# A change to a kernel

A Trainium2 kernel in raw Bass. Each change is traced through the code before it is run; then its result is given, and at the end why.

## The inputs

From the reference program:

~~~python
D_MODEL = 1024
BATCH = 1
SEQ = 256
DEPTH = 2
N_EVEN = (DEPTH + 1) // 2
N_ODD = DEPTH // 2
GROUP_WIDTH = D_MODEL // 2
RET_HEADS = 4
RET_HEAD_DIM = GROUP_WIDTH // RET_HEADS
RET_W = RET_HEADS * RET_HEAD_DIM
RET_THETA = 10000.0
DIFF_HEADS = 4
DIFF_HEAD_DIM = GROUP_WIDTH // (2 * DIFF_HEADS)
DIFF_V_DIM = 2 * DIFF_HEAD_DIM
DIFF_QK_W = 2 * DIFF_HEADS * DIFF_HEAD_DIM
DIFF_V_W = DIFF_HEADS * DIFF_V_DIM
ROPE_THETA = 500000.0
DIFF_ROT_DIM = DIFF_HEAD_DIM // 4
MLA_HEADS = 4
MLA_Q_RANK = 256
MLA_KV_RANK = 128
MLA_NOPE = 64
MLA_ROPE = 32
MLA_V = GROUP_WIDTH // MLA_HEADS
GLA_HEADS = 4
GLA_K_DIM = GROUP_WIDTH // 2 // GLA_HEADS
GLA_V_DIM = GROUP_WIDTH // GLA_HEADS
GLA_K_W = GLA_HEADS * GLA_K_DIM
GLA_V_W = GLA_HEADS * GLA_V_DIM
GLA_GATE_RANK = 16
GLA_TAU = 16.0
CHUNK = 64
Q_BLOCK = 128
N_GROUPS = 4
EXPERTS_PER_GROUP = 8
N_EXPERTS = N_GROUPS * EXPERTS_PER_GROUP
TOP_K_IN_GROUP = 2
D_EXPERT = 512
MOE_BLOCK = 128
ALPHA = (2.0 * DEPTH) ** 0.25
def setup_inputs(seed=0):
    out = dict(first_inputs(seed))
    for name, value in second_inputs(seed + 1).items():
        if name != "x":
            out[name + "_2"] = value
    return out
def setup_inputs(seed=0):
    import zlib
    import numpy as np
    out = dict(_drawn_inputs(seed))
    spreads = {}
    factors = {'ev_lk1': 6.237,
     'ev_lq2': 6.317,
     'ev_lk2': 2.933,
     'ev_subln': 8.0,
     'od_q_norm': 8.0,
     'od_w_uq': 3.669,
     'od_kv_norm': 8.0,
     'od_gla_w2_f': 4.565,
     'od_gla_w2_b': 4.024,
     'od_gla_norm': 8.0,
     'moe_b_grp': 8.0,
     'moe_b_exp': 8.0,
     'pool_scale_2': 8.0,
     'hgrn_norm_g_2': 8.0}
    for name, (base, spread) in spreads.items():
        noise = np.random.default_rng([zlib.crc32(name.encode()), seed]).standard_normal(out[name].shape)
        drawn = base * np.exp(spread * noise) if base else spread * noise
        out[name] = __import__('jax').numpy.asarray(drawn.astype(out[name].dtype))
    for name, factor in factors.items():
        out[name] = (out[name] * factor).astype(out[name].dtype)
    return out
~~~

## The kernel

This version passes the check below. Parts that the changes do not touch are left out, as marked.

~~~python
from contextlib import ExitStack
import concourse.bass as bass
import numpy as np
from concourse import mybir
F32 = mybir.dt.float32
I32 = mybir.dt.int32
U8 = mybir.dt.uint8
ALU = mybir.AluOpType
ACT = mybir.ActivationFunctionType
AXX = mybir.AxisListType.X
P = 128
T = 256
NB = T // P
D = 1024
KT = D // P
BANK = 512
HEADS = 4
HD = 128
DIFF_D = 64
MLA_NOPE, MLA_ROPE, MLA_QR, MLA_KVR = 64, 32, 256, 128
MLA_QD = MLA_NOPE + MLA_ROPE
# ... lines 22 to 31 left out
LN_EPS = 1e-5
RMS_EPS = 1e-6
# ... lines 34 to 54 left out
def constant_tables():
# ... lines 56 to 67 left out
    at = slice(MLA_NOPE, MLA_QD)
# ... lines 69 to 75 left out
    cols, at = {}, 0
# ... lines 77 to 79 left out
    return np.concatenate(list(parts.values()), axis=1), cols
# ... lines 81 to 103 left out
class Step:
    def __init__(self, sem, count):
        self.sem, self.count = sem, count
class Queue:
    def __init__(self, sem):
        self.sem, self.count, self.met, self.items = sem, 0, {}, []
    def wait(self, step):
        if self.met.get(id(step.sem), 0) < step.count:
            self.met[id(step.sem)] = step.count
            self.items.append(("wait", step.sem, step.count))
    def do(self, emit, after=(), chain=True):
        for step in after:
            self.wait(step)
        if chain and self.count:
            self.wait(Step(self.sem, self.count))
        self.count += 1
        self.items.append(("run", emit, self.sem, 1))
        return Step(self.sem, self.count)
    def dma(self, out, in_, sem, count, after=()):
        for step in after:
            self.wait(step)
        self.items.append(("run", lambda e: e.dma_start(out, in_), sem, 16))
        return Step(sem, count)
    def play(self, engine):
        for kind, what, *rest in self.items:
            if kind == "wait":
# ... lines 130 to 133 left out
class Tiles:
    pass
class Bank:
    def __init__(self, tile):
        self.tile, self.free = tile, []
class Banks:
    def __init__(self, banks):
        self.banks, self.n = banks, 0
    def take(self):
        self.n += 1
        return self.banks[(self.n - 1) % len(self.banks)]
class Ring:
    def __init__(self, slots, sems, plan, queue):
        self.slots, self.sems, self.plan, self.queue = slots, sems, plan, queue
        self.asked, self.loaded, self.released = 0, 0, [None] * len(plan)
    def next(self, key):
        n = self.asked
        self.asked += 1
        assert self.plan[n][0] == key, (self.plan[n][0], key)
        src = self.plan[n][1]
        a, b = src.shape[1:]
        k = n % len(self.slots)
        view = self.slots[k][:, 0:a * b].rearrange("p (a b) -> p a b", a=a)
        return n, view, Step(self.sems[k], 16 * (n // len(self.slots) + 1))
    def release(self, n, step):
        self.released[n] = step
    def load(self):
        k = len(self.slots)
        while self.loaded < len(self.plan):
# ... lines 163 to 167 left out
            dst = self.slots[n % k][:, 0:a * b].rearrange("p (a b) -> p a b", a=a)
            self.queue.dma(dst, src, self.sems[n % k], 16 * (n // k + 1), after=[self.released[n - k]] if n >= k else [])
            self.loaded += 1
class Engines:
    def __init__(self, new_sem, name):
        self.sems = []
        def sem(what):
            self.sems.append(new_sem(f"{name}_{what}"))
            return self.sems[-1]
        self.sem = sem
        self.pe, self.act, self.dve, self.pool, self.sp = (Queue(sem(w)) for w in ("pe_done", "act_done", "dve_done", "pool_done", "sp_done"))
# ... lines 179 to 187 left out
class Arena:
    def __init__(self, tile, words):
        self.tile, self.words, self.at = tile, words, 0
    def restart(self):
        self.at = 0
    def take(self, *shape):
        n = int(np.prod(shape))
        assert self.at + n <= self.words, (self.at, n, self.words)
        v = self.tile[:, self.at:self.at + n]
        self.at += n
        if len(shape) == 2:
            v = v.rearrange("p (a b) -> p a b", a=shape[0])
# ... lines 200 to 205 stand in the diff
            for i, (lhs, rhs) in enumerate(parts):
                ins = e.matmul(out, lhs, rhs, start=i == 0, stop=i == len(parts) - 1)
        return ins
    return q.pe.do(emit, after=list(bank.free) + list(after), chain=False)
def transposes(q, bank, ident, pairs, after=()):
# ... lines 211 to 214 left out
    return q.pe.do(emit, after=list(bank.free) + list(after), chain=False)
# ... lines 216 to 219 left out
def rows(w, k=KT):
    return w.rearrange("(p k) n -> p k n", k=k)
def tiled_rows(w):
    return w.rearrange("(k p) n -> p k n", p=P)
def moe_plan(A, layer):
    out = []
    for g in range(N_EXPERTS // PAIR):
        for name, per in (("gate", KT // 2), ("up", KT // 2), ("down", FT_E // 2)):
            w = A["moe_w_" + name]
            for half in range(2):
                for j in range(PAIR):
                    k = KT if name != "down" else FT_E
                    src = rows(w[layer, PAIR * g + j], k)[:, half * per:(half + 1) * per, :]
# ... lines 233 to 239 stand in the diff
        plan.append((("od_in", c), rows(A["od_w_in"][0])[:, :, a:b]))
    plan += [(("od_out", c), tiled_rows(A["od_w_out"][0])[:, :, 256 * c:256 * c + 256]) for c in range(4)]
    plan += moe_plan(A, 1)
    for layer in range(DEPTH):
        plan += ffn_plan(A, layer, 1)
        plan += [(("in2", c), rows(A["w_in_2"][layer])[:, :, 256 * c:256 * c + 256]) for c in range(10)]
        plan += [(("out2", c), tiled_rows(A["w_out_2"][layer])[:, :, 256 * c:256 * c + 256]) for c in range(4)]
# ... lines 247 to 262 left out
def to_feature_major(k, q, after_block):
    done = []
    for tb in range(NB):
        for half in range(2):
# ... lines 267 to 270 left out
            dst = k.xT[:, 4 * half:4 * half + 4, tb * P:(tb + 1) * P]
# ... lines 272 to 279 left out
def load_norm(k, q, n):
    sem, free = k.norm_sem[n % 2], k.norm_free[n % 2]
    for i, row in enumerate(k.norm_rows[n]):
        q.pool.dma(k.norm_gb[n % 2][:, i, :], row.partition_broadcast(P), sem, 32 * (n // 2 + 1), after=free)
def layer_norm(k, q, after_block):
# ... lines 285 to 287 left out
    gb_here = Step(k.norm_sem[n % 2], 32 * (n // 2 + 1))
    block_done = []
    for tb in range(NB):
# ... lines 291 to 293 left out
        q.dve.do(lambda e, tb=tb: e.bn_aggr(k.mv[:, tb, :], k.bn[:, tb, :]))
        var = q.dve.do(lambda e, tb=tb: e.tensor_scalar(k.ve[:, tb:tb + 1], k.mv[:, tb, 1:2], LN_EPS, None, ALU.add))
        rstd = q.pool.do(lambda e, tb=tb: e.tensor_tensor(k.rstd[:, tb:tb + 1], k.ve[:, tb:tb + 1], k.neg_half[:, 0:1], ALU.pow),
                         after=[var])
        q.dve.do(lambda e, tb=tb: e.tensor_scalar(k.x_tok[:, tb, :], k.acc[:, tb, :], k.mv[:, tb, 0:1], k.rstd[:, tb:tb + 1],
                                                  ALU.subtract, ALU.mult), after=[rstd] + k.x_free)
        q.dve.do(lambda e, tb=tb: e.tensor_tensor(k.x_tok[:, tb, :], k.x_tok[:, tb, :], gb[:, 0, :], ALU.mult), after=[gb_here])
        block_done.append(q.dve.do(lambda e, tb=tb: e.tensor_tensor(k.x_tok[:, tb, :], k.x_tok[:, tb, :], gb[:, 1, :], ALU.add)))
# ... lines 302 to 307 left out
def project(k, q, key, parts):
    n, w, here = k.ring.next(key)
    bank = k.banks.take()
    groups = []
    for kind, c0, c1, *at in parts:
        if kind == "tok":
            for tb in range(NB):
                out = bank.tile[:, at[0] + tb * (c1 - c0):at[0] + (tb + 1) * (c1 - c0)]
                groups.append((out, [(k.xT[:, i, tb * P:(tb + 1) * P], w[:, i, c0:c1]) for i in range(KT)]))
        else:
            out = bank.tile[at[0]:at[0] + c1 - c0, at[1]:at[1] + T]
            groups.append((out, [(w[:, i, c0:c1], k.xT[:, i, :]) for i in range(KT)]))
    step = product(q, bank, groups, after=[here] + k.xT_ready)
    k.ring.release(n, step)
    return bank, step
FEAT2 = [("feat", 0, 128, 0, 0), ("feat", 128, 256, 0, T)]
TOK = [("tok", 0, 256, 0)]
def evacuate(k, q, bank, step, dst, src=None, scale=None, func=None, engine="act"):
    src = bank.tile[:, :] if src is None else src
    if func is None:
        func = ACT.Copy
    if engine == "act":
        got = q.act.do(lambda e, src=src, func=func: e.activation(dst, src, func, scale=1.0 if scale is None else scale), after=[step], chain=False)
    elif scale is None:
        got = q.dve.do(lambda e, src=src: e.tensor_copy(dst, src), after=[step], chain=False)
    else:
        got = q.dve.do(lambda e, src=src: e.tensor_scalar(dst, src, scale, None, ALU.mult), after=[step], chain=False)
    bank.free = [got]
    return got
def token_major(k, q, key, dst, func=None):
    bank, step = project(k, q, key, TOK)
    return evacuate(k, q, bank, step, dst, bank.tile[:, :].rearrange("p (a b) -> p a b", a=NB), func=func)
def rotate(k, q, raw, out, cos, sin, swap, after, at=slice(0, P)):
    bank = k.banks.take()
    view = bank.tile[at, :].rearrange("p (a b) -> p a b", a=2)
    swapped = product(q, bank, [(view[:, i, :], [(swap, raw[:, i, :])]) for i in range(2)], after=after)
    q.dve.do(lambda e: e.tensor_tensor(out, raw, mid_bcast(cos, 2), ALU.mult), after=after)
    tmp = k.rot_tmp[at, :].rearrange("p (a b) -> p a b", a=2)
    got = q.dve.do(lambda e: e.tensor_tensor(tmp, view, mid_bcast(sin, 2), ALU.mult), after=[swapped])
    bank.free = [got]
    return q.dve.do(lambda e: e.tensor_tensor(out, out, tmp, ALU.add))
def out_projection(k, q, name, mix_ready):
    done = []
    for c in range(4):
        n, w, here = k.ring.next((name, c))
        bank = k.banks.take()
        view = bank.tile[:, :].rearrange("p (a b) -> p a b", a=NB)
        groups = [(view[:, tb, :], [(k.mixT[:, i, tb * P:(tb + 1) * P], w[:, i, :]) for i in range(KT)]) for tb in range(NB)]
        step = product(q, bank, groups, after=[here] + mix_ready)
        k.ring.release(n, step)
        cols = slice(256 * c, 256 * c + 256)
        got = q.dve.do(lambda e, cols=cols, view=view: e.scalar_tensor_tensor(
            out=k.acc[:, :, cols], in0=k.x_tok[:, :, cols], scalar=ALPHA, in1=view, op0=ALU.mult, op1=ALU.add),
            after=[step] + k.x_ready, chain=False)
        bank.free = [got]
        done.append(got)
    return [done, done]
def mix_transposes(k, q, src, base, after):
    done = []
    for half in range(2):
        bank = k.banks.take()
        view = bank.tile[:, :].rearrange("p (i t) -> p i t", i=2)
        pairs = [(view[:, i, tb * P:(tb + 1) * P], src[:, tb, (2 * half + i) * P:(2 * half + i + 1) * P])
                 for i in range(2) for tb in range(NB)]
        step = transposes(q, bank, k.ident, pairs, after=after)
        dst = k.mixT[:, base + 2 * half:base + 2 * half + 2, :]
        done.append(evacuate(k, q, bank, step, dst, view, engine="act" if half else "dve"))
    return done
def sums_of_squares(k, q, banks, steps, groups, width, out):
    for b, (bank, step) in enumerate(zip(banks, steps)):
        for g in range(groups):
            got = q.act.do(lambda e, bank=bank, b=b, g=g: e.activation(
                k.junk[:, 0:width], bank[:, g * width:(g + 1) * width], ACT.Square,
                accum_out=out[:, b * groups + g:b * groups + g + 1]), after=[step])
    return got
# ... lines 383 to 474 stand in the diff
        s = q.dve.do(lambda e, i=i: e.tensor_reduce(lam[:, i:i + 1], k.lqk[:, 2 * i, :], AXX, ALU.add))
    s = q.act.do(lambda e: e.activation(lam[:, 0:2], lam[:, 0:2], ACT.Exp), after=[s])
# ... lines 477 to 516 stand in the diff
    step = transposes(q, bank, k.ident, [(view[:, kb, b * P:(b + 1) * P], p[:, b, kb * P:(kb + 1) * P])
                                         for kb in range(NB) for b in range(NB)], after=[p_ready])
    for s in pt_free:
        q.act.wait(s)
    got = evacuate(k, q, bank, step, pt, view)
    out = []
    for tb in range(NB):
# ... lines 524 to 530 stand in the diff
    flat = lambda a: a.rearrange("p a b -> p (a b)")
    refs = k.refs
    if forward:
        got = q.dve.do(lambda e: e.tensor_tensor_scan(flat(b), k.tab("scan")[:, 0:n * T], flat(la), 0.0, ALU.mult, ALU.add), after=ready)
        tot = b[:, :, CHUNK - 1::CHUNK]
    else:
        q.dve.do(lambda e: e.tensor_tensor(flat(f)[:, 1:n * T], flat(la)[:, 0:n * T - 1], k.tab("scan")[:, 1:n * T], ALU.mult), after=ready)
        q.dve.do(lambda e: e.memset(flat(f)[:, 0:1], 0.0))
        q.dve.do(lambda e: e.tensor_tensor_scan(flat(b), k.tab("scan")[:, 0:n * T], flat(f), 0.0, ALU.mult, ALU.add))
        got = q.dve.do(lambda e: e.tensor_tensor(refs[:, 3, 0:n, :], b[:, :, CHUNK - 1::CHUNK], la[:, :, CHUNK - 1::CHUNK], ALU.add))
        tot = refs[:, 3, 0:n, :]
    q.dve.do(lambda e: e.memset(refs[:, 0:2, :, :], 0.0))
    q.dve.do(lambda e, tot=tot: e.tensor_copy(refs[:, 0, 0:n, 0::2], tot[:, :, 0::2]))
    q.dve.do(lambda e, tot=tot: e.tensor_copy(refs[:, 1, 0:n, 1:2], tot[:, :, 1:2]))
    q.dve.do(lambda e, tot=tot: e.tensor_tensor(refs[:, 1, 0:n, 0:1], tot[:, :, 0:1], tot[:, :, 1:2], ALU.add))
    q.dve.do(lambda e, tot=tot: e.tensor_scalar(refs[:, 1, 0:n, 3:4], tot[:, :, 2:3], -1.0, None, ALU.mult))
    mask_base = 0 if forward else len(LEVELS)
    work_free = []
    for m in (8,) + LEVELS:
# ... lines 550 to 553 left out
        else:
            at = size // 2 - (1 if forward else 0)
# ... lines 556 to 558 left out
        q.dve.do(lambda e, fv=fv, bv=bv, mid=mid, width=width: e.tensor_tensor(fv, bv, bcast(mid, width), ALU.subtract))
        d = q.dve.do(lambda e: e.scalar_tensor_tensor(out=flat(f), in0=flat(f), scalar=-1.0, in1=flat(f), op0=ALU.mult, op1=ALU.min))
        ex = q.act.do(lambda e: e.activation(flat(f), flat(f), ACT.Exp), after=[d])
# ... lines 562 to 564 left out
        for side in range(2):
            bank = k.banks_b.take()
            if m == 8:
                sb, tb = (0, 1) if forward else (1, 0)
# ... lines 569 to 589 left out
    if forward:
        for side in range(2):
# ... lines 592 to 594 left out
            for i in range(2):
                r, j = heads_on(side, i)
                for blk in range(NB):
                    ts = slice(blk * P, (blk + 1) * P)
                    groups.append((view[:, 2 * i + blk, :], [(kT[r, j, ts], qT[r, j, ts])]))
            step = product(q, bank, groups, after=ready)
            mask = k.masks[:, 2 * len(LEVELS), :]
            got = q.dve.do(lambda e, side=side, view=view, mask=mask: e.copy_predicated(diag[:, side, :, :], mid_bcast(mask, 4), view),
                           after=[step])
            bank.free = [got]
# ... lines 605 to 611 stand in the diff
        for side in range(2):
            for i in range(2):
                h = head_of(side, i)
                vs = slice(h * HD, (h + 1) * HD)
                parts = [(diag[:, side, 2 * i + tb, :], v[:, tb, vs])]
                if crosses[tb] is not None:
                    parts.append((crosses[tb][:, side, i, :], v[:, 1 - tb, vs]))
                groups.append((o_banks[tb].tile[:, vs], parts))
        steps.append(product(q, o_banks[tb], groups, after=ready))
    return o_banks, steps
def gated_rms(k, q, o_banks, steps, gain, gate, gate_ready, y):
    ss = sums_of_squares(k, q, [b.tile for b in o_banks], steps, HEADS, HD, k.hrs)
    rs = rms_scale(k, q, k.hrs, 8, HD, RMS_EPS, ss)
    for tb in range(NB):
# ... lines 626 to 630 left out
        o_banks[tb].free = [got]
# ... lines 632 to 636 left out
def mla_gla_mixer(k, q):
    A = k.arena
# ... lines 639 to 644 left out
    e1, pt = A.take(NB, T), A.take(NB, T)
    tmp = A.take(HEADS, T)
    lr_at = A.words - 2 * T
    A.at = lr_at
    lr = A.take(2, T)
    bank, step = project(k, q, ("od_in", 0), TOK)
# ... lines 651 to 653 left out
    rs = rms_scale(k, q, k.hrs, 2, MLA_QR, RMS_EPS, sq)
    rk = rms_scale(k, q, k.hrs[:, 8:10], 2, MLA_KVR, RMS_EPS, sk)
    for b in range(NB):
        a = q.dve.do(lambda e, b=b, bank=bank: e.tensor_scalar(cq[:, b, :], bank.tile[:, b * 256:(b + 1) * 256], k.hrs[:, b:b + 1], None, ALU.mult), after=[rs])
    bank.free = [a]
# ... lines 659 to 663 left out
    bank2.free = [kr]
    tb_bank = k.banks.take()
    view = tb_bank.tile[:, :].rearrange("p (a b) -> p a b", a=2)
    step = transposes(q, tb_bank, k.ident, [(view[:, j, b * P:(b + 1) * P], cq[:, b, j * P:(j + 1) * P]) for j in range(2) for b in range(NB)], after=[a])
    for j in range(2):
        cq_done = q.dve.do(lambda e, j=j, view=view: e.tensor_scalar(cqT[:, j, :], view[:, j, :], k.q_norm[:, j:j + 1], None, ALU.mult), after=[step, k.params])
    tb_bank.free = [cq_done]
    tb2 = k.banks.take()
    step = transposes(q, tb2, k.ident, [(tb2.tile[:, b * P:(b + 1) * P], ckv[:, b, :]) for b in range(NB)], after=[c])
    ckv_done = q.dve.do(lambda e: e.tensor_scalar(ckvT[:, 0, :], tb2.tile[:, 0:T], k.kv_norm[:, 0:1], None, ALU.mult), after=[step])
    tb2.free = [ckv_done]
    for pair in range(2):
        bank = k.banks.take()
        groups = [(bank.tile[0:MLA_QD, i * T:(i + 1) * T],
                   [(k.w_uq[:, j, (2 * pair + i) * MLA_QD:(2 * pair + i + 1) * MLA_QD], cqT[:, j, :]) for j in range(2)]) for i in range(2)]
        step = product(q, bank, groups, after=[cq_done, k.params])
        src = bank.tile[0:MLA_QD, :].rearrange("p (a b) -> p a b", a=2)
        q_raw = evacuate(k, q, bank, step, qh[0:MLA_QD, 2 * pair:2 * pair + 2, :], src)
        bank = k.banks.take()
        groups = [(bank.tile[0:MLA_NOPE, i * T:(i + 1) * T], [(k.w_ukv[:, (2 * pair + i) * 192:(2 * pair + i) * 192 + MLA_NOPE], ckvT[:, 0, :])])
                  for i in range(2)]
        step = product(q, bank, groups, after=[ckv_done])
        src = bank.tile[0:MLA_NOPE, :].rearrange("p (a b) -> p a b", a=2)
        k_raw = evacuate(k, q, bank, step, kh[0:MLA_NOPE, 2 * pair:2 * pair + 2, :], src)
        bank = k.banks.take()
# ... lines 689 to 691 left out
        step = product(q, bank, groups, after=[ckv_done])
        v_done = evacuate(k, q, bank, step, v[:, :, 256 * pair:256 * pair + 256], bank.tile[:, :].rearrange("p (a b) -> p a b", a=2), engine="dve")
    cos, sin, swap = (k.tab(n)[ropes, :] for n in ("mla_cos", "mla_sin", "mla_swap"))
    for pair in range(2):
        part = qh[ropes, 2 * pair:2 * pair + 2, :]
        bank = k.banks.take()
        view = bank.tile[ropes, :].rearrange("p (a b) -> p a b", a=2)
        step = product(q, bank, [(view[:, i, :], [(swap, part[:, i, :])]) for i in range(2)], after=[q_raw])
        t2 = k.rot_tmp[ropes, :].rearrange("p (a b) -> p a b", a=2)
        g = q.dve.do(lambda e, view=view, t2=t2: e.tensor_tensor(t2, view, mid_bcast(sin, 2), ALU.mult), after=[step])
        bank.free = [g]
        q.dve.do(lambda e, part=part: e.tensor_tensor(part, part, mid_bcast(cos, 2), ALU.mult))
        q_done = q.dve.do(lambda e, part=part, t2=t2: e.tensor_tensor(part, part, t2, ALU.add))
    bank = k.banks.take()
    step = product(q, bank, [(bank.tile[ropes, 0:T], [(swap, kr_raw[:, 0, :])])], after=[kr])
    g = q.dve.do(lambda e, bank=bank: e.tensor_tensor(k.rot_tmp[ropes, 0:T], bank.tile[ropes, 0:T], sin, ALU.mult), after=[step])
    bank.free = [g]
    q.dve.do(lambda e: e.tensor_tensor(kr_raw[:, 0, :], kr_raw[:, 0, :], cos, ALU.mult))
# ... lines 710 to 716 stand in the diff
        for i in range(2):
            h = 2 * pair + i
            bank = k.banks_b.take()
# ... lines 720 to 726 stand in the diff
            bank = k.banks_b.take()
# ... lines 728 to 734 stand in the diff
            step = product(q, out_bank, [(out_bank.tile[:, i * T:(i + 1) * T],
                                          [(v[:, kb, h * HD:(h + 1) * HD], pt[:, kb, :]) for kb in range(NB)])], after=[got, v_done])
            pt_free = [step]
        mixed.append(evacuate(k, q, out_bank, step, k.mixT[:, 2 * pair:2 * pair + 2, :], out_bank.tile[:, :].rearrange("p (a b) -> p a b", a=2)))
    A.restart()
    v, gate = A.take(NB, 512), A.take(NB, 512)
# ... lines 741 to 747 left out
    for s in pt_free + [mixed[-1], p]:
        q.act.wait(s)
        q.dve.wait(s)
    q_ready = []
    bank, step = project(k, q, ("od_in", 3), FEAT2)
    q_ready.append(evacuate(k, q, bank, step, gq, bank.tile[:, :].rearrange("p (a b) -> p a b", a=2), scale=64 ** -0.5))
    bank, step = project(k, q, ("od_in", 4), FEAT2)
# ... lines 755 to 763 left out
        bank = k.banks.take()
        view = bank.tile[:, :].rearrange("p (a b) -> p a b", a=2)
        step = product(q, bank, [(view[:, j, :], [(k.gla_w2[0:GATE_RANK, way, j * P:(j + 1) * P], lr[0:GATE_RANK, way, :])]) for j in range(2)],
                       after=[lr_done, k.params])
        for j in range(2):
            z = q.dve.do(lambda e, way=way, j=j, view=view: e.tensor_scalar(zt[:, j, :], view[:, j, :], k.gla_b[:, way, j:j + 1], None, ALU.add), after=[step])
        bank.free = [z]
        ln = log_sigmoid(k, q, zt, la[way], [z])
        q.dve.do(lambda e, way=way: e.scalar_tensor_tensor(out=la[way], in0=zt, scalar=0.0, in1=la[way], op0=ALU.min, op1=ALU.subtract), after=[ln])
        steps.append(q.dve.do(lambda e, way=way: e.tensor_scalar(la[way], la[way], 1.0 / GLA_TAU, None, ALU.mult)))
    k.work_free = []
    for way, cross in enumerate((cross_f, cross_b)):
        for s in k.work_free:
            q.dve.wait(s)
        done = decayed_scores(k, q, la[way], gq, gk, rows_of, diag, cross, q_ready + [steps[way]], way == 0, [clear], work)
    o_banks, o_steps = decayed_values(k, q, diag, (cross_b, cross_f), lambda side, i: 2 * i + side, v, done + [v_done])
    got = gated_rms(k, q, o_banks, o_steps, k.gla_norm[:, :], gate, g_done, y)
    return out_projection(k, q, "od_out", mixed + mix_transposes(k, q, y, 4, [got]))
def pool_hgrn_mixer(k, q, layer):
    A = k.arena
    A.restart()
    y = k.acc
    gate, v = A.take(NB, 512), A.take(NB, 512)
# ... lines 787 to 792 left out
        bank, step = project(k, q, ("in2", c), [("tok", 0, 256, 0)])
# ... lines 794 to 808 left out
    la_done = q.dve.do(lambda e: e.scalar_tensor_tensor(out=la, in0=f, scalar=0.0, in1=la, op0=ALU.min, op1=ALU.subtract))
    if layer == 1:
# ... lines 811 to 822 left out
        la_done = q.dve.do(lambda e: e.tensor_tensor(la, la, work[1], ALU.add), after=[d])
# ... lines 824 to 826 left out
    mixed = []
    for half in range(2):
# ... lines 829 to 836 left out
        for i in range(2):
            g = 2 * half + i
            got = q.act.do(lambda e, g=g, i=i, bank=bank: e.activation(k.mixT[:, g, :], bank.tile[:, i * T:(i + 1) * T], ACT.Copy,
                                                                       scale=k.pool_scale[:, layer, g:g + 1]), after=[step])
        bank.free = [got]
        mixed.append(got)
    q.dve.wait(mixed[-1])
    done = decayed_scores(k, q, la, qT, kT, rows_of, diag, cross, [q_done, kk, la_done], True, [clear], work)
    o_banks, o_steps = decayed_values(k, q, diag, (None, cross), lambda side, i: 2 * side + i, v, done + [v_done])
    got = gated_rms(k, q, o_banks, o_steps, k.hgrn_g[:, layer, :], gate, g_done, y)
    return out_projection(k, q, "out2", mixed + mix_transposes(k, q, y, 4, [got]))
def ffn(k, q):
# ... lines 849 to 889 left out
    done = [[], []]
# ... lines 891 to 901 left out
def route(k, q, layer):
    R = k.route
# ... lines 904 to 923 left out
    ex = q.act.do(lambda e: e.activation(R.gl, R.gl, ACT.Exp), after=[d])
# ... lines 925 to 964 left out
def experts(k, q, buf, ring, ready):
# ... lines 966 to 971 left out
    def select(g):
# ... lines 973 to 979 left out
        sel_step[g] = Step(q.dve.sem, q.dve.count)
# ... lines 981 to 985 left out
    def gather(g):
        i = g % 2
        got = []
        for half in range(2):
# ... lines 990 to 993 left out
            if g >= 2:
                (q.act if half == 0 else q.dve).wait(gate_step[g - 2])
# ... lines 996 to 999 left out
        if g >= 3:
            q.act.wait(comb[g - 3])
        wT_step[g] = (step, evacuate(k, q, bank, step, buf.sel_wT[g % 3], bank.tile[:, 0:T]))
    def paired(bank_of, name, g, halves, per, lhs, n_cols, after):
        for half in range(halves):
# ... lines 1005 to 1013 left out
            free = [s for b in bank_of for s in b.free] if half == 0 else []
# ... lines 1015 to 1033 left out
    for g in range(n_pairs):
# ... lines 1035 to 1042 left out
        if g:
            q.dve.wait(comb_hT)
# ... lines 1045 to 1052 left out
        if g:
            q.act.wait(down_step)
# ... lines 1055 to 1059 left out
        for n in range(2):
            eng = q.act if n == 0 else q.dve
            if g >= 2:
                eng.wait(comb[g - 2])
            y_step[g].append(evacuate(k, q, y_banks[n], down_step, buf.y[i][:, BANK * n:BANK * n + BANK], engine="act" if n == 0 else "dve"))
    return combine(n_pairs - 1)
def moe(k, q, layer, nc, new_sem, A):
# ... lines 1067 to 1070 left out
    last = experts(k, q, buf, k.ring, [routed, base])
    q.play(nc, [k.ring])
    most_value = nc.values_load(k.most[0:1, 0:1], min_val=0, max_val=T)
    with nc.If(most_value > CAP):
        with nc.Fori(1, (most_value + (CAP - 1)) // CAP):
            over = Engines(new_sem, f"over{layer}")
            ring_sems = [over.sem("slot0"), over.sem("slot1")]
# ... lines 1078 to 1091 left out
def build(nc, A, out, taps=None):
    table, cols = constant_tables()
    with ExitStack() as ctx:
        ctx.enter_context(nc.allow_non_contiguous_dma("small parameters"))
        def sb(name, shape, dt=F32):
            return ctx.enter_context(nc.sbuf_tensor(name, shape, dt))
# ... lines 1098 to 1102 left out
        k.ident = k.tab("ident")
        k.neg_half = k.tab("neg_half")
        k.masks = sb("level_masks", [P, 2 * len(LEVELS) + 1, P], U8)
        k.x_tok, k.acc = sb("x_tok", [P, NB, D]), sb("acc", [P, NB, D])
        k.xT, k.mixT = sb("xT", [P, KT, T]), sb("mixT", [P, KT, T])
        k.norm_gb = [sb(f"norm_gb{i}", [P, 2, D]) for i in range(2)]
# ... lines 1109 to 1115 stand in the diff
        k.rank, k.gate_w = (sb(name, [P, NB, N_EXPERTS])[:, :, :] for name in ("rank", "gate_w"))
        k.most = sb("most", [1, 1], I32)
        R = k.route = Tiles()
        R.gl, R.goh = (sb(name, [P, NB, N_GROUPS])[:, :, :] for name in ("group_logits", "group_hot"))
        R.el, R.oh1, R.oh2, R.hot = (sb(name, [P, NB, N_EXPERTS])[:, :, :] for name in ("expert_logits", "first_hot", "second_hot", "chosen_hot"))
        R.gmax, R.m1, R.m2, R.top = (sb(name, [P, NB])[:, :] for name in ("group_max", "first_max", "second_max", "place"))
        k.ret_decay, k.neg_rate = sb("ret_decay", [P, 2 * HEADS]), sb("neg_rate", [P, 2 * HEADS])
        k.lqk, k.lam = sb("lqk", [P, 4, DIFF_D]), sb("lam", [P, 4])
# ... lines 1124 to 1130 left out
        k.w_exp = [sb(f"w_exp{i}", [P, KT, N_EXPERTS]) for i in range(DEPTH)]
        k.b_grp, k.b_exp = sb("b_grp", [P, DEPTH, N_GROUPS]), sb("b_exp", [P, DEPTH, N_EXPERTS])
        slots = [sb(f"ring{i}", [P, SLOT]) for i in range(RING)]
        k.pool_or_distance = sb("wide_tables", [P, NB * 4 * T])
        k.distance = k.pool_or_distance[:, 0:2 * NB * T].rearrange("p (w s t) -> p w s t", w=2, s=NB)
        k.pool_mat = k.pool_or_distance[:, :].rearrange("p (s g t) -> p s g t", s=NB, g=4)
# ... lines 1137 to 1143 stand in the diff
        k.norm_sem = [new_sem("norm_a_loaded"), new_sem("norm_b_loaded")]
        k.norm_free, k.norm_no = [[], []], 0
        k.norm_rows = []
        for layer in range(DEPTH):
            k.norm_rows += [(A["ln1_g"][layer], A["ln1_b"][layer]), (A["ln2_g"][layer], A["ln2_b"][layer])]
        for layer in range(DEPTH):
# ... lines 1150 to 1156 left out
        k.distance_here = q.act.dma(k.pool_or_distance[:, 0:2 * NB * T], A["distance"], wide_sem, 16)
# ... lines 1158 to 1184 left out
        for dst, src in small:
            q.act.dma(dst, src, par_sem, 16 * len(small))
        k.params = Step(par_sem, 16 * len(small))
        load_norm(k, q, 0)
        load_norm(k, q, 1)
        for queue in (q.pe, q.dve, q.act, q.pool):
            queue.wait(tab_here)
# ... lines 1192 to 1194 left out
        def tap(name):
            if taps is not None and name in taps:
                s = q.act.dma(taps[name].rearrange("(b p) d -> p b d", p=P), k.x_tok[:, :, :], out_sem, 16 * (tap.n + 1), after=k.x_ready)
                tap.n += 1
                q.act.wait(s)
# ... lines 1200 to 1208 left out
        k.pool_here = q.act.dma(k.pool_or_distance[:, :], A["pool_mat"], wide_sem, 32, after=[Step(q.dve.sem, q.dve.count)])
# ... lines 1210 to 1217 left out
        q.act.wait(stored)
# ... lines 1219 to 1242 left out
~~~

## The check

Each version is built for the chip and then run in the instruction-level simulator with its race detector on. The run must end, and the outputs must be finite and agree with the reference within bounds. A version can fail by a data race, a semaphore race, a deadlock, NaN or inf, wrong values, a read of memory that it has not written, or a refusal by the build. The simulator fills memory that was never written with NaN and refuses most reads of bytes that still belong to an earlier tile. The race detector takes semaphore waits and drains, with what follows from them, as order. Queue order serves between TensorE's matmuls and transposes, except in the row-tile case below; on another engine it does not order a compute instruction's write after an earlier compute instruction's read, whatever the distance. It also counts as data races, when nothing orders them, two engines on one PSUM bank and 32-partition quadrant, reads included; two matmuls from different row tiles of one tiling mode into one bank and quadrant; and two Pool instructions in which different Q7 cores both read or both write the same 16 partitions, the cores being counted from each operand's start partition. A wait on an engine's compute instruction covers its earlier compute instructions. Most reads of SBUF or PSUM bytes last written under another tensor's name are refused, padding included.

## Change 1, to the kernel above

~~~diff
--- before.py
+++ after.py
@@ -200,6 +200,14 @@
         elif len(shape) == 3:
             v = v.rearrange("p (a b c) -> p a b c", a=shape[0], b=shape[1])
         return v
+def interleave(*streams):
+    streams = list(streams)
+    while streams:
+        for s in list(streams):
+            try:
+                next(s)
+            except StopIteration:
+                streams.remove(s)
 def product(q, bank, groups, after=()):
     def emit(e):
         for out, parts in groups:
@@ -233,7 +241,7 @@
                     out.append(((name, g, half, j), src))
     return out
 def weight_plan(A):
-    plan = [(("ev_in", c), rows(A["ev_w_in"][0])[:, :, 256 * c:256 * c + 256]) for c in range(14)]
+    plan = [(("ev_in", c), rows(A["ev_w_in"][0])[:, :, 256 * c:256 * c + 256]) for c in (8, 9, 10, 11, 12, 13, 0, 1, 2, 3, 4, 5, 6, 7)]
     plan += [(("ev_out", c), tiled_rows(A["ev_w_out"][0])[:, :, 256 * c:256 * c + 256]) for c in range(4)]
     plan += moe_plan(A, 0)
     for c, (a, b) in enumerate(OD_COLUMNS):
@@ -383,92 +391,86 @@
 def rms_scale(k, q, sums, n, width, eps, after):
     a = q.dve.do(lambda e: e.tensor_scalar(sums[:, 0:n], sums[:, 0:n], 1.0 / width, eps, ALU.mult, ALU.add), after=[after])
     return q.pool.do(lambda e: e.tensor_tensor(sums[:, 0:n], sums[:, 0:n], k.neg_half[:, 0:n], ALU.pow), after=[a])
-def softmax_rows(k, q, bank, step, e_out, scale, tag):
+def softmax_rows(k, q, bank, step, e_out, scale, tag, free):
     view = bank.tile[:, :].rearrange("p (a b) -> p a b", a=NB)
-    q.dve.do(lambda e: e.tensor_reduce(tag[:, 0:2], view, AXX, ALU.max), after=[step] + k.soft_free)
+    q.dve.do(lambda e: e.tensor_reduce(tag[:, 0:2], view, AXX, ALU.max), after=[step])
     neg = q.dve.do(lambda e: e.tensor_scalar(tag[:, 2:4], tag[:, 0:2], -scale, None, ALU.mult))
     for b in range(NB):
         got = q.act.do(lambda e, b=b: e.activation(e_out[:, b, :], view[:, b, :], ACT.Exp, bias=tag[:, 2 + b:3 + b], scale=scale,
-                                                   accum_out=tag[:, 4 + b:5 + b]), after=[neg] + k.soft_free)
+                                                   accum_out=tag[:, 4 + b:5 + b]), after=[neg] + free)
     bank.free = [got]
     return got
+def rotated(k, q, c0, dst, which, raw, got):
+    for pair in range(2):
+        bank, step = project(k, q, ("ev_in", c0 + pair), FEAT2)
+        for s in got.raw_free:
+            q.act.wait(s)
+        here = evacuate(k, q, bank, step, raw, bank.tile[:, :].rearrange("p (a b) -> p a b", a=2))
+        yield
+        done = rotate(k, q, raw, dst[:, 2 * pair:2 * pair + 2, :], k.tab(which + "_cos"), k.tab(which + "_sin"),
+                      k.tab(which + "_swap"), [here])
+        got.raw_free = [done]
+        got.last = done
+        yield
+def diff_heads(k, q, heads, b, dq, dk, dv, ready, lam_ready, o_banks, o_steps):
+    scale = DIFF_D ** -0.5
+    for h in heads:
+        ex = []
+        for m, e_out in enumerate((b.e1, b.e2)):
+            r = slice(m * DIFF_D, (m + 1) * DIFF_D)
+            bank = k.banks_b.take()
+            view = bank.tile[:, :].rearrange("p (a b) -> p a b", a=NB)
+            step = product(q, bank, [(view[:, i, :], [(dq[r, h, i * P:(i + 1) * P], dk[r, h, :])]) for i in range(NB)], after=ready)
+            ex.append(softmax_rows(k, q, bank, step, e_out, scale, b.tags[:, m, :], b.free))
+        yield
+        tags = b.tags
+        q.dve.do(lambda e, tags=tags: e.reciprocal(tags[:, :, 6:8], tags[:, :, 4:6]), after=ex)
+        q.dve.do(lambda e, tags=tags: e.tensor_scalar(tags[:, 1, 6:8], tags[:, 1, 6:8], k.lam[:, 2:3], None, ALU.mult), after=[lam_ready])
+        for i in range(NB):
+            q.dve.do(lambda e, i=i, tags=tags: e.tensor_scalar(b.e2[:, i, :], b.e2[:, i, :], tags[:, 1, 6 + i:7 + i], None, ALU.mult))
+            p = q.dve.do(lambda e, i=i, tags=tags: e.scalar_tensor_tensor(out=b.e1[:, i, :], in0=b.e1[:, i, :], scalar=tags[:, 0, 6 + i:7 + i],
+                                                               in1=b.e2[:, i, :], op0=ALU.mult, op1=ALU.add))
+        yield
+        turned, o_steps[h] = probabilities_times_v(k, q, b.e1, b.pt, p, b.pt_free, dv, h, ready[-1], o_banks)
+        b.pt_free = [o_steps[h][1]]
+        b.free = [turned, p]
+        yield
+def retention_heads(k, q, heads, b, rq, rk, rv, ready, rates, o_banks, o_steps):
+    for h in heads:
+        decay, scores = b.e2, b.e1
+        q.dve.do(lambda e, h=h, decay=decay: e.tensor_scalar(decay, k.distance[:, 0, :, :], k.neg_rate[:, h:h + 1], None, ALU.mult),
+                 after=[rates, k.distance_here] + b.free)
+        arg = q.dve.do(lambda e, h=h, decay=decay: e.scalar_tensor_tensor(out=decay, in0=k.distance[:, 1, :, :], scalar=k.neg_rate[:, HEADS + h:HEADS + h + 1],
+                                                             in1=decay, op0=ALU.mult, op1=ALU.add))
+        dec = q.act.do(lambda e, decay=decay: e.activation(decay, decay, ACT.Exp), after=[arg])
+        yield
+        bank = k.banks_b.take()
+        view = bank.tile[:, :].rearrange("p (a b) -> p a b", a=NB)
+        step = product(q, bank, [(view[:, sb, :], [(rk[:, h, sb * P:(sb + 1) * P], rq[:, h, :])]) for sb in range(NB)], after=ready)
+        got = q.dve.do(lambda e, scores=scores, view=view, decay=decay: e.scalar_tensor_tensor(out=scores, in0=view, scalar=HD ** -0.5, in1=decay, op0=ALU.mult, op1=ALU.mult),
+                       after=[step, dec])
+        bank.free = [got]
+        yield
+        o_steps[h] = [product(q, o_banks[tb], [(o_banks[tb].tile[:, h * HD:(h + 1) * HD],
+                                                [(scores[:, sb, tb * P:(tb + 1) * P], rv[:, sb, h * HD:(h + 1) * HD]) for sb in range(NB)])],
+                              after=[got]) for tb in range(NB)]
+        b.free = [o_steps[h][1]]
+        yield
 def retention_diff_mixer(k, q):
     A = k.arena
     A.restart()
-    qk_raw, qk = A.take(2, T), {}
-    for name in ("rq", "rk"):
-        qk[name] = A.take(HEADS, T)
-    v, gate = A.take(NB, 512), A.take(NB, 512)
-    decay, scores = A.take(NB, T), A.take(NB, T)
-    raw_free = []
-    def rotated(c0, name, which):
-        nonlocal raw_free
-        for pair in range(2):
-            bank, step = project(k, q, ("ev_in", c0 + pair), FEAT2)
-            q.act.wait(step)
-            for s in raw_free:
-                q.act.wait(s)
-            got = evacuate(k, q, bank, step, qk_raw, bank.tile[:, :].rearrange("p (a b) -> p a b", a=2))
-            done = rotate(k, q, qk_raw, qk[name][:, 2 * pair:2 * pair + 2, :], k.tab(which + "_cos"), k.tab(which + "_sin"),
-                          k.tab(which + "_swap"), [got])
-            raw_free = [done]
-        return done
-    q.act.do(lambda e: e.activation(k.neg_rate[:, :], k.ret_decay[:, :], ACT.Exp), after=[k.params])
-    rates = q.dve.do(lambda e: e.tensor_scalar(k.neg_rate[:, :], k.neg_rate[:, :], -1.0, None, ALU.mult),
-                     after=[Step(q.act.sem, q.act.count)])
-    rq = rotated(0, "rq", "ret")
-    rk = rotated(2, "rk", "ret")
-    for c in range(2):
-        rv = token_major(k, q, ("ev_in", 4 + c), v[:, :, 256 * c:256 * c + 256])
-    for c in range(2):
-        rg = token_major(k, q, ("ev_in", 6 + c), gate[:, :, 256 * c:256 * c + 256], func=ACT.Silu)
-    o_banks = [k.banks.take() for _ in range(NB)]
-    o_step = [None] * NB
-    scores_free = []
-    for h in range(HEADS):
-        q.dve.do(lambda e, h=h: e.tensor_scalar(decay, k.distance[:, 0, :, :], k.neg_rate[:, h:h + 1], None, ALU.mult),
-                 after=[rates, k.distance_here])
-        arg = q.dve.do(lambda e, h=h: e.scalar_tensor_tensor(out=decay, in0=k.distance[:, 1, :, :], scalar=k.neg_rate[:, HEADS + h:HEADS + h + 1],
-                                                             in1=decay, op0=ALU.mult, op1=ALU.add))
-        dec = q.act.do(lambda e: e.activation(decay, decay, ACT.Exp), after=[arg])
-        bank = k.banks_b.take()
-        view = bank.tile[:, :].rearrange("p (a b) -> p a b", a=NB)
-        step = product(q, bank, [(view[:, sb, :], [(qk["rk"][:, h, sb * P:(sb + 1) * P], qk["rq"][:, h, :])]) for sb in range(NB)],
-                       after=[rq, rk])
-        got = q.dve.do(lambda e, view=view: e.scalar_tensor_tensor(out=scores, in0=view, scalar=HD ** -0.5, in1=decay,
-                                                                   op0=ALU.mult, op1=ALU.mult), after=[step, dec] + scores_free)
-        bank.free = [got]
-        for tb in range(NB):
-            out = o_banks[tb].tile[:, h * HD:(h + 1) * HD]
-            o_step[tb] = product(q, o_banks[tb], [(out, [(scores[:, sb, tb * P:(tb + 1) * P], v[:, sb, h * HD:(h + 1) * HD])
-                                                        for sb in range(NB)])], after=[got, rv])
-        scores_free = [o_step[1]]
     y = k.acc
-    for tb in range(NB):
-        for h in range(HEADS):
-            i = tb * HEADS + h
-            q.dve.do(lambda e, tb=tb, h=h, i=i, o_banks=o_banks: e.bn_stats(k.hbn[:, i, :], o_banks[tb].tile[:, h * HD:(h + 1) * HD]), after=[o_step[tb]])
-            q.dve.do(lambda e, i=i: e.bn_aggr(k.hmv[:, i, :], k.hbn[:, i, :]))
-    var = q.dve.do(lambda e: e.tensor_scalar(k.hrs[:, 0:8], k.hmv[:, :, 1], LN_EPS, None, ALU.add))
-    rs = q.pool.do(lambda e: e.tensor_tensor(k.hrs[:, 0:8], k.hrs[:, 0:8], k.neg_half[:, 0:8], ALU.pow), after=[var])
-    for tb in range(NB):
-        for h in range(HEADS):
-            i = tb * HEADS + h
-            got = q.dve.do(lambda e, tb=tb, h=h, i=i, o_banks=o_banks: e.tensor_scalar(
-                y[:, tb, h * HD:(h + 1) * HD], o_banks[tb].tile[:, h * HD:(h + 1) * HD], k.hmv[:, i, 0:1], k.hrs[:, i:i + 1],
-                ALU.subtract, ALU.mult), after=[rs])
-        o_banks[tb].free = [got]
-    got = q.dve.do(lambda e: e.tensor_tensor(y[:, :, 0:512], y[:, :, 0:512], gate, ALU.mult), after=[rg])
-    mix_a = mix_transposes(k, q, y, 0, [got])
-    A.at = qk_words = 2 * T
-    for name in ("dq", "dk"):
-        qk[name] = A.take(HEADS, T)
-    dv = A.take(NB, 512)
-    e1, e2, pt = A.take(NB, T), A.take(NB, T), A.take(NB, T)
-    dq = rotated(8, "dq", "dif")
-    dk = rotated(10, "dk", "dif")
-    for c in range(2):
-        vr = token_major(k, q, ("ev_in", 12 + c), dv[:, :, 256 * c:256 * c + 256])
+    raw = A.take(2, T)
+    dq, dk, rq, rk = (A.take(HEADS, T) for _ in range(4))
+    dv, rv, gate = (A.take(NB, 512) for _ in range(3))
+    bufs = []
+    for i in range(2):
+        b = Tiles()
+        b.e1, b.e2, b.pt = A.take(NB, T), A.take(NB, T), A.take(NB, T)
+        b.tags, b.free, b.pt_free = k.tags[:, 2 * i:2 * i + 2, :], [], []
+        bufs.append(b)
+    a = q.act.do(lambda e: e.activation(k.neg_rate[:, :], k.ret_decay[:, :], ACT.Exp), after=[k.params])
+    rates = q.dve.do(lambda e: e.tensor_scalar(k.neg_rate[:, :], k.neg_rate[:, :], -1.0, None, ALU.mult), after=[a])
     lam = k.lam
     for i in range(2):
         q.dve.do(lambda e, i=i: e.tensor_tensor(k.lqk[:, 2 * i, :], k.lqk[:, 2 * i, :], k.lqk[:, 2 * i + 1, :], ALU.mult), after=[k.params])
@@ -477,40 +479,66 @@
     q.dve.do(lambda e: e.tensor_tensor(lam[:, 2:3], lam[:, 1:2], lam[:, 0:1], ALU.subtract), after=[s])
     neg_lam = q.dve.do(lambda e: e.tensor_scalar(lam[:, 2:3], lam[:, 2:3], -LAM_INIT, None, ALU.add))
     q.dve.do(lambda e: e.tensor_scalar(k.subln[:, :], k.subln[:, :], 1.0 - LAM_INIT, None, ALU.mult), after=[k.params])
-    o_banks = [k.banks.take() for _ in range(NB)]
-    k.soft_free = []
-    pt_free = []
-    scale = DIFF_D ** -0.5
-    tags = k.tags
-    for h in range(HEADS):
-        ex = []
-        for m, e_out in enumerate((e1, e2)):
-            r = slice(m * DIFF_D, (m + 1) * DIFF_D)
-            bank = k.banks_b.take()
-            view = bank.tile[:, :].rearrange("p (a b) -> p a b", a=NB)
-            step = product(q, bank, [(view[:, b, :], [(qk["dq"][r, h, b * P:(b + 1) * P], qk["dk"][r, h, :])]) for b in range(NB)],
-                           after=[dq, dk])
-            ex.append(softmax_rows(k, q, bank, step, e_out, scale, tags[:, m, :]))
-        q.dve.do(lambda e: e.reciprocal(tags[:, :, 6:8], tags[:, :, 4:6]), after=ex)
-        q.dve.do(lambda e: e.tensor_scalar(tags[:, 1, 6:8], tags[:, 1, 6:8], lam[:, 2:3], None, ALU.mult), after=[neg_lam])
-        for b in range(NB):
-            q.dve.do(lambda e, b=b: e.tensor_scalar(e2[:, b, :], e2[:, b, :], tags[:, 1, 6 + b:7 + b], None, ALU.mult))
-            p = q.dve.do(lambda e, b=b: e.scalar_tensor_tensor(out=e1[:, b, :], in0=e1[:, b, :], scalar=tags[:, 0, 6 + b:7 + b],
-                                                               in1=e2[:, b, :], op0=ALU.mult, op1=ALU.add))
-        o_step = probabilities_times_v(k, q, e1, pt, p, pt_free, dv, h, vr, o_banks)
-        pt_free = [o_step[1]]
-        k.soft_free = [o_step[1]]
-    ss = sums_of_squares(k, q, [b.tile for b in o_banks], o_step, HEADS, HD, k.hrs)
+    got = Tiles()
+    got.raw_free = []
+    interleave(rotated(k, q, 8, dq, "dif", raw, got))
+    dq_done = got.last
+    interleave(rotated(k, q, 10, dk, "dif", raw, got))
+    dk_done = got.last
+    for c in range(2):
+        dv_done = token_major(k, q, ("ev_in", 12 + c), dv[:, :, 256 * c:256 * c + 256])
+    def retention_projections():
+        yield from rotated(k, q, 0, rq, "ret", raw, got)
+        got.rq = got.last
+        yield from rotated(k, q, 2, rk, "ret", raw, got)
+        got.rk = got.last
+        for c in range(2):
+            got.rv = token_major(k, q, ("ev_in", 4 + c), rv[:, :, 256 * c:256 * c + 256])
+            yield
+        for c in range(2):
+            got.gate = token_major(k, q, ("ev_in", 6 + c), gate[:, :, 256 * c:256 * c + 256], func=ACT.Silu)
+            yield
+    o_banks, o_steps = [k.banks_o.take() for _ in range(NB)], [None] * HEADS
+    ready = [dq_done, dk_done, dv_done]
+    interleave(*[diff_heads(k, q, (2 * i, 2 * i + 1), bufs[i], dq, dk, dv, ready, neg_lam, o_banks, o_steps) for i in range(2)],
+               retention_projections())
+    last = [o_steps[3][tb] for tb in range(NB)]
+    ss = sums_of_squares(k, q, [b.tile for b in o_banks], last, HEADS, HD, k.hrs)
     rs = rms_scale(k, q, k.hrs, 8, HD, RMS_EPS, ss)
     for tb in range(NB):
         for h in range(HEADS):
             i = tb * HEADS + h
-            got = q.dve.do(lambda e, tb=tb, h=h, i=i, o_banks=o_banks: e.scalar_tensor_tensor(
+            done = q.dve.do(lambda e, tb=tb, h=h, i=i, o_banks=o_banks: e.scalar_tensor_tensor(
                 out=y[:, tb, 512 + h * HD:512 + (h + 1) * HD], in0=o_banks[tb].tile[:, h * HD:(h + 1) * HD], scalar=k.hrs[:, i:i + 1],
-                in1=k.subln[:, :], op0=ALU.mult, op1=ALU.mult), after=[rs])
-        o_banks[tb].free = [got]
-    mix_b = mix_transposes(k, q, y[:, :, 512:1024], 4, [got])
-    return out_projection(k, q, "ev_out", mix_a + mix_b)
+                in1=k.subln[:, :], op0=ALU.mult, op1=ALU.mult), after=[rs], chain=h == 0)
+        o_banks[tb].free = [done]
+    o_banks, o_steps = [k.banks_o.take() for _ in range(NB)], [None] * HEADS
+    mixed = []
+    def diff_out():
+        yield
+        yield
+        mixed.extend(mix_transposes(k, q, y[:, :, 512:1024], 4, [done]))
+    ready = [got.rq, got.rk, got.rv]
+    interleave(*[retention_heads(k, q, (2 * i, 2 * i + 1), bufs[i], rq, rk, rv, ready, rates, o_banks, o_steps) for i in range(2)], diff_out())
+    for tb in range(NB):
+        for h in range(HEADS):
+            i = tb * HEADS + h
+            q.dve.do(lambda e, tb=tb, h=h, i=i, o_banks=o_banks: e.bn_stats(k.hbn[:, i, :], o_banks[tb].tile[:, h * HD:(h + 1) * HD]), after=[o_steps[3][tb]],
+                     chain=False)
+        for h in range(HEADS):
+            i = tb * HEADS + h
+            q.dve.do(lambda e, i=i: e.bn_aggr(k.hmv[:, i, :], k.hbn[:, i, :]), chain=h == 0)
+    var = q.dve.do(lambda e: e.tensor_scalar(k.hrs[:, 0:8], k.hmv[:, :, 1], LN_EPS, None, ALU.add))
+    rs = q.pool.do(lambda e: e.tensor_tensor(k.hrs[:, 0:8], k.hrs[:, 0:8], k.neg_half[:, 0:8], ALU.pow), after=[var])
+    for tb in range(NB):
+        for h in range(HEADS):
+            i = tb * HEADS + h
+            done = q.dve.do(lambda e, tb=tb, h=h, i=i, o_banks=o_banks: e.tensor_scalar(
+                y[:, tb, h * HD:(h + 1) * HD], o_banks[tb].tile[:, h * HD:(h + 1) * HD], k.hmv[:, i, 0:1], k.hrs[:, i:i + 1],
+                ALU.subtract, ALU.mult), after=[rs], chain=h == 0)
+        o_banks[tb].free = [done]
+    done = q.dve.do(lambda e: e.tensor_tensor(y[:, :, 0:512], y[:, :, 0:512], gate, ALU.mult), after=[got.gate])
+    return out_projection(k, q, "ev_out", mixed + mix_transposes(k, q, y, 0, [done]))
 def probabilities_times_v(k, q, p, pt, p_ready, pt_free, v, h, v_ready, o_banks):
     bank = k.banks_b.take()
     view = bank.tile[:, :].rearrange("p (a b) -> p a b", a=NB)
@@ -524,7 +552,7 @@
         out.append(product(q, o_banks[tb], [(o_banks[tb].tile[:, h * HD:(h + 1) * HD],
                                              [(pt[:, kb, tb * P:(tb + 1) * P], v[:, kb, h * HD:(h + 1) * HD]) for kb in range(NB)])],
                            after=[got, v_ready]))
-    return out
+    return step, out
 def decayed_scores(k, q, la, qT, kT, heads_on, diag, cross, ready, forward, first, work):
     n = la.shape[1]
     b, f, qf, kf = work
@@ -605,7 +633,7 @@
     k.work_free = work_free
     return [got, Step(q.act.sem, q.act.count), Step(q.dve.sem, q.dve.count)]
 def decayed_values(k, q, diag, crosses, head_of, v, ready):
-    o_banks = [k.banks.take() for _ in range(NB)]
+    o_banks = [k.banks_o.take() for _ in range(NB)]
     steps = []
     for tb in range(NB):
         groups = []
@@ -710,7 +738,7 @@
     k_done = q.dve.do(lambda e: e.tensor_tensor(kh[ropes, :, :], mid_bcast(kr_raw[:, 0, :], HEADS), mid_bcast(k.rot_tmp[ropes, 0:T], HEADS), ALU.add))
     lr_bank, step = project(k, q, ("od_in", 2), [("feat", 0, GATE_RANK, 0, 0), ("feat", GATE_RANK, 2 * GATE_RANK, 0, T)])
     lr_done = evacuate(k, q, lr_bank, step, lr[0:GATE_RANK, :, :], lr_bank.tile[0:GATE_RANK, :].rearrange("p (a b) -> p a b", a=2))
-    k.soft_free, pt_free = [], []
+    soft_free, pt_free = [], []
     mixed = []
     for pair in range(2):
         out_bank = k.banks.take()
@@ -720,7 +748,7 @@
             view = bank.tile[:, :].rearrange("p (a b) -> p a b", a=NB)
             step = product(q, bank, [(view[:, b, :], [(qh[0:MLA_QD, h, b * P:(b + 1) * P], kh[0:MLA_QD, h, :])]) for b in range(NB)],
                            after=[q_done, k_done, k_raw])
-            ex = softmax_rows(k, q, bank, step, e1, MLA_QD ** -0.5, k.tags[:, 0, :])
+            ex = softmax_rows(k, q, bank, step, e1, MLA_QD ** -0.5, k.tags[:, 0, :], soft_free)
             q.dve.do(lambda e: e.reciprocal(k.tags[:, 0, 6:8], k.tags[:, 0, 4:6]), after=[ex])
             for b in range(NB):
                 p = q.dve.do(lambda e, b=b: e.tensor_scalar(e1[:, b, :], e1[:, b, :], k.tags[:, 0, 6 + b:7 + b], None, ALU.mult))
@@ -728,7 +756,7 @@
             view = bank.tile[:, :].rearrange("p (a b) -> p a b", a=NB)
             step = transposes(q, bank, k.ident, [(view[:, kb, b * P:(b + 1) * P], e1[:, b, kb * P:(kb + 1) * P])
                                                  for kb in range(NB) for b in range(NB)], after=[p])
-            k.soft_free = [step]
+            soft_free = [step]
             for s in pt_free:
                 q.act.wait(s)
             got = evacuate(k, q, bank, step, pt, view)
@@ -1109,7 +1137,7 @@
         k.bn, k.mv = sb("bn", [P, NB, 12]), sb("mv", [P, NB, 2])
         k.ve, k.rstd = sb("ve", [P, NB]), sb("rstd", [P, NB])
         k.hbn, k.hmv, k.hrs = sb("head_bn", [P, 8, 6]), sb("head_mv", [P, 8, 2]), sb("head_rs", [P, 16])
-        k.tags = sb("softmax_stats", [P, 2, 8])
+        k.tags = sb("softmax_stats", [P, 4, 8])
         k.rot_tmp = sb("rot_tmp", [P, 2 * T])
         k.junk = k.rot_tmp[:, 0:T]
         k.refs = sb("level_refs", [P, 4, HEADS, 4])
@@ -1137,7 +1165,7 @@
         words = (nc.sbuf_bytes_remaining // 4 // 64) * 64 - 64
         k.arena = Arena(sb("arena", [P, words]), words)
         k.all_banks = [Bank(ctx.enter_context(nc.psum_tensor(f"bank{i}", [P, BANK], F32))) for i in range(8)]
-        k.banks, k.banks_b = Banks(k.all_banks[0:4]), Banks(k.all_banks[4:8])
+        k.banks, k.banks_o, k.banks_b = Banks(k.all_banks[0:2]), Banks(k.all_banks[2:4]), Banks(k.all_banks[4:8])
         q = Engines(new_sem, "main")
         k.ring = Ring(slots, [new_sem(f"slot{i}_loaded") for i in range(RING)], weight_plan(A), q.sp)
         x_sem, tab_sem, par_sem, wide_sem, out_sem = (new_sem(n) for n in ("x_loaded", "tables_loaded", "params_loaded", "wide_loaded", "out_stored"))
~~~

### Trace

1. Hunks in order.
 - `interleave` is new: it runs generators round-robin at build time.
 - `weight_plan` reorders the `ev_in` slices to 8..13, then 0..7.
 - `softmax_rows` takes `free` in place of `k.soft_free`, and its DVE reduce loses that wait.
 - `rotated`, `diff_heads` and `retention_heads` are new generators. They use `raw`, `k.rot_tmp`, two sets of e1/e2/pt/tags, `k.banks`, `k.banks_b` and `k.banks_o`.
 - `retention_diff_mixer` runs the diff half first, overlapped with the retention projections, then the retention heads. The arena takes are new and several DVE ops get `chain=h == 0`.
 - `probabilities_times_v` also returns the transpose step.
 - `decayed_values` takes its banks from `banks_o`, and MLA uses a local `soft_free`.
 - `k.tags` grows to [P, 4, 8]; `k.banks` becomes banks 0-1, `banks_o` 2-3, `banks_b` stays 4-7.

2. Ring order. Do the `ring.next` keys follow the plan? dq asks 8, 9; dk 10, 11; dv 12, 13. The projections then ask 0, 1 (rq), 2, 3 (rk), 4, 5, 6, 7. `assert self.plan[n][0] == key` holds.

3. Rounds of the first `interleave` (d0, d1, projections). Each diff head has three yields, so two heads take six rounds.
 - Round 1: scores of heads 0 and 2; rq pair 0 evacuated.
 - Round 2: head 0 and 2 combination; rq pair 0 rotated.
 - Round 3: transposes and values; rq pair 1 evacuated.
 - Rounds 4 to 6: heads 1 and 3 likewise; rq pair 1 rotated in 4, rk pair 0 evacuated in 5 and rotated in 6.
 - Round 7: both diff streams end; rk pair 1 evacuated.
 - Round 8: rk pair 1 rotated.
 - Rounds 9 to 12: rv c=0, rv c=1, gate c=0, gate c=1.
So the last DVE work of diff is queued before the rk pair 1 rotation.

4. Softmax buffers. Can ACT overwrite e1 or e2 while the previous head still reads them? `b.free = [turned, p]` holds the PE transpose that read e1 and the DVE op that read e2, and the Exp has `after=[neg] + free`. The reduce into tags[0:2] follows `after=ex` waits of the previous head on DVE, so the ACT reads of the bias are over. pt is guarded by `q.act.wait(s)` on `pt_free`. The two streams have separate tags slices 0:2 and 2:4.

5. `raw`. ACT writes it after waiting `got.raw_free`, the final DVE add. That add chains behind the multiply waiting on `swapped`, the PE read. Both readers are covered.

6. `rot_tmp`. In `rotate`, DVE writes `tmp` with `got`, and the last op `e.tensor_tensor(out, out, tmp, ALU.add)` reads it. `k.junk = k.rot_tmp[:, 0:T]` is the same memory. After the interleave, `sums_of_squares` has ACT write `k.junk[:, 0:width]`, columns 0..127. What orders the ACT write after the DVE add of rk pair 1, queued in round 8?
 - The ACT Square has `after=[step]`, with `last = o_steps[3][tb]`, PE products queued in round 6. Their DVE dependence is `p` from round 5, before the rotation.
 - ACT's chain waits only on its own earlier instructions. Those queued after round 8 are four evacuations, each waiting for a PE projection.
 - `raw_free` would have made ACT wait for this add, but only at the start of another `rotated` trip, and rk pair 1 is the last one.

7. Does a PE projection carry the order in? With two `k.banks`, each pair takes A for the projection and B for the rotation. Round 9 (rv c=0) takes A, whose `free` is the ACT evacuation. Round 10 (rv c=1) takes B, whose `bank.free = [got]` is the DVE multiply writing tmp. The add is the next DVE instruction, one count higher, and is not covered. Gate c=0 and c=1 get banks freed by ACT. The other waits of `project` are `here` (a weight load, itself gated by PE releases) and `xT_ready`, from before the mixer. Nothing in rounds 9 to 12 waits on that add.

8. Does a DVE op queued later get waited for by the Square? After round 8 the next DVE instruction is the one in `rms_scale`, which waits `ss`, the Squares themselves. So the add reading `rot_tmp` columns 0..127 and the Square writing them have no semaphore path. In time the add is probably long done, but four projections' worth of delay is not a wait. In the old code, softmax and `p` on DVE came after the last rotation and fed the PE step, which supplied that order. The overlap removed it.

9. Remaining: the retention phase. `decay` (e2) is written by DVE after `b.free`, which starts as `[turned, p]`; scores (e1) follow on the same queue. For the second head `b.free` is the PE value product that read the scores. Covered.

10. `o_banks` for retention are the same banks 2-3. `o_banks[tb].free = [done]` is set before the new take, and `product` waits `bank.free`. The ACT reads precede through `rs`. Columns per head are separate and each start/stop group is emitted whole on PE, so one group's clear cannot hit an open one.

11. The `chain=h == 0` groups: bn_stats writes disjoint hbn slices, the first bn_aggr of each block chains behind all of them, and `var` chains. The y writes are disjoint. The `done` closure in `diff_out` is read in round 3, before its reassignment. Heads 2 and 3 belong to the second stream, so `o_steps[3]` is last queued on PE.

12. Space: arena takes are 512 + 4096 + 3072 + 3072 = 10752 words. The arena's total size and the other mixers' full takes are partly left out, so no total can be formed. The lines in which the experts and ffn take their banks are also left out.

13. Weighing: the `rot_tmp` pair (DVE add of rk pair 1 against ACT Square into `k.junk`) is unordered on every schedule, and a detector that follows waits should report it whatever the timing. The Trainium skill's overview describes the engines as running in parallel, synchronized only through semaphores, with unsynced access to one memory a hazard. No earlier fault was found. A data race is forecast.

Verdict before the run: it fails with a data race (chance of passing: 7 in 100).

### Result

The version failed with a data race.

~~~text
RaceCondition: Single-core race (core 0)
WRITE(rot_tmp) without proper synchronization with prior op READ(rot_tmp) which is DVE instruction #75, but this WRITE is only synchronized with DVE instructions through #74.
Prior Instruction I-2960 : DVE TensorTensor wait:S[main_dve_done]>=74 out=[dt.float32@arena_set+4096:[[10752, 128], [1, 512]]] in=[dt.float32@arena_set+4096:[[10752, 128], [1, 512]], dt.float32@rot_tmp_set:[[512, 128], [1, 512]]] op=AluOpType.add  update:S[main_dve_done]++1
Current Instruction I-2558 : ACT Activation wait:S[main_act_done]>=38 out=[dt.float32@rot_tmp_set:[[512, 128], [1, 128]], dt.float32@head_rs_set:[[16, 128], [1, 1]]] in=[dt.float32@bank2_set:[[512, 128], [1, 128]], 0, 1, 0] func=ActivationFunctionType.Square  update:S[main_act_done]++1
~~~

## Trying a fix

Steps 6 to 8 found this fault. DVE instruction #75 (I-2960) is the closing add of rk pair 1 and reads `rot_tmp`. The ACT Square I-2558 writes columns 0 to 127 through `k.junk`, with DVE covered only through 74. A repair must make ACT wait for that add, recorded as `got.rk`.

~~~diff
--- before.py
+++ after.py
@@ -504,4 +504,5 @@
                retention_projections())
     last = [o_steps[3][tb] for tb in range(NB)]
+    q.act.wait(got.rk)
     ss = sums_of_squares(k, q, [b.tile for b in o_banks], last, HEADS, HD, k.hrs)
     rs = rms_scale(k, q, k.hrs, 8, HD, RMS_EPS, ss)
~~~

ACT now waits for the add itself before the first Square, so all DVE reads and writes of `rot_tmp` precede every write of `k.junk`. The add is queued earlier and needs nothing from the Squares, so no wait cycle arises, and no count or space changes. The remaining risk is in what the race hid: left-out users of the smaller `k.banks`. The printed retention phase appears ordered. Chance of passing: 83 in 100.

The patched version passed the check.

The pass shows that the check finds no second fault behind the first. The patched version was not run on a chip. The wait cures the fault: it names the last DVE reader of `rot_tmp`, and ACT's own queue carries it to all the Squares. It keeps the interleaving and gives up only the freedom of the Squares to start before that add. Passing `got.rk` in the `after` of the first Square would serve as well. The try's "must" is too strong: the Squares could also write their unused results to bytes that no pending instruction still uses.

## Why change 1 failed

The deciding rule, in the check and the message, is that waits make order; the Trainium skill's overview likewise says engines synchronize only through semaphores. The passing kernel had the same alias, but there softmax and `p` on DVE followed the last rotation, and the PE `step` before the Square depended on them. A late add would corrupt `rk`. Several projections lie between, so harm on a chip is unclear (not run).

The trace in hindsight. The forecast was right. Steps 6 and 7 decided it, and they hold: step 7 foresaw that the order would stop one count short of the add. Step 12 left the arena total open; the message's row length of 10752 equals the trace's sum, so these takes fit with nothing over. It also left the experts' and ffn's banks to omitted lines; the patched version, which adds only one ACT wait, passes the check.

To carry over. When a change moves work so that another engine's scratch write follows a different producer, list every name for those bytes and find a wait, direct or through other waits, that covers the last reads and writes of them: a bank's `free` step may cover only the instruction before it.
